# A change to a kernel

A Trainium2 kernel in Tile for eight cores. Each change is traced through the code before it is run; then its result is given, and at the end why.

## The inputs

From the reference program:

~~~python
D_MODEL = 1024
BATCH = 1
SEQ = 512
DEPTH = 1
GRID_W = 64
D_A = D_MODEL
A_BLOCKS = 16
A_BW = D_A // A_BLOCKS
CONV_W = 4
RG_C = 8.0
N_HEADS = 16
HEAD_DIM = 64
D_B = N_HEADS * HEAD_DIM
WIN_R = 8
WIN_C = 16
IN_SPLITS = (D_A, D_A, D_B, D_B, D_B, D_B, D_MODEL, D_MODEL)
IN_COLS = sum(IN_SPLITS)
EPS = 1e-6
kernel_name = "hybrid_rglru_natten_gated_encoder"
_drawn_inputs = setup_float32
def setup_float32(seed: int = 0) -> dict:
    key = jax.random.key(0)
    ks = jax.random.split(key, 26)
    n = lambda k, shp, s: jax.random.normal(k, shp, jnp.float32) * s
    def lam_init(k):
        a0 = jax.random.uniform(k, (DEPTH, D_A), jnp.float32, 0.9, 0.999)
        u = a0 ** (1.0 / RG_C)
        return jnp.log(u) - jnp.log1p(-u)
    return {
        "x": n(ks[0], (BATCH, SEQ, D_MODEL), 1.0),
        "c": n(ks[1], (BATCH, D_MODEL), 1.0),
        "g_pre": 1.0 + n(ks[2], (DEPTH, D_MODEL), 0.02),
        "w_c": n(ks[3], (DEPTH, D_MODEL, 3 * D_MODEL), D_MODEL ** -0.5),
        "b_c": n(ks[4], (DEPTH, 3 * D_MODEL), 0.02),
        "w_in": n(ks[5], (DEPTH, D_MODEL, IN_COLS), D_MODEL ** -0.5),
        "conv_w": n(ks[6], (DEPTH, CONV_W, D_A), CONV_W ** -0.5),
        "conv_b": n(ks[7], (DEPTH, D_A), 0.02),
        "w_r_f": n(ks[8], (DEPTH, A_BLOCKS, A_BW, A_BW), A_BW ** -0.5),
        "b_r_f": n(ks[9], (DEPTH, D_A), 0.02),
        "w_i_f": n(ks[10], (DEPTH, A_BLOCKS, A_BW, A_BW), A_BW ** -0.5),
        "b_i_f": n(ks[11], (DEPTH, D_A), 0.02),
        "lam_f": lam_init(ks[12]),
        "w_r_b": n(ks[13], (DEPTH, A_BLOCKS, A_BW, A_BW), A_BW ** -0.5),
        "b_r_b": n(ks[14], (DEPTH, D_A), 0.02),
        "w_i_b": n(ks[15], (DEPTH, A_BLOCKS, A_BW, A_BW), A_BW ** -0.5),
        "b_i_b": n(ks[16], (DEPTH, D_A), 0.02),
        "lam_b": lam_init(ks[17]),
        "rpb": n(ks[18], (DEPTH, N_HEADS, 2 * WIN_R - 1, 2 * WIN_C - 1), 0.1),
        "w_pa": n(ks[19], (DEPTH, D_A, D_MODEL), D_A ** -0.5),
        "w_pb": n(ks[20], (DEPTH, D_B, D_MODEL), D_B ** -0.5),
        "w_o": n(ks[21], (DEPTH, D_MODEL, D_MODEL), D_MODEL ** -0.5),
        "g_final": 1.0 + n(ks[22], (D_MODEL,), 0.02),
    }
def setup_float32(seed=0):
    import zlib
    import numpy as np
    out = dict(_drawn_inputs(seed))
    spreads = {}
    factors = {'g_pre': 3.217,
     'b_r_f': 41.145,
     'b_i_f': 30.907,
     'b_r_b': 44.594,
     'b_i_b': 30.159,
     'rpb': 8.0,
     'g_final': 7.741}
    for name, (base, spread) in spreads.items():
        noise = np.random.default_rng([zlib.crc32(name.encode()), seed]).standard_normal(out[name].shape)
        drawn = base * np.exp(spread * noise) if base else spread * noise
        out[name] = __import__('jax').numpy.asarray(drawn.astype(out[name].dtype))
    for name, factor in factors.items():
        out[name] = (out[name] * factor).astype(out[name].dtype)
    return out
def setup_inputs():
    return {k: jnp.asarray(v).astype(jnp.bfloat16) for k, v in setup_float32(0).items()}
~~~

## The kernel

This version passes the check below. Lines that stand in the diff are not repeated here, as marked.

~~~python
import numpy as np
import concourse.bass as bass
from concourse import mybir
BF = mybir.dt.bfloat16
F32 = mybir.dt.float32
ACT = mybir.ActivationFunctionType
ALU = mybir.AluOpType
AX = mybir.AxisListType
GROUPS = [list(range(8))]
NEG = -1e30
def input_shard_spec():
    c8 = ("core_a", "core_b", "hbm")
    return {
        "x": (None, c8, None),
        "w_c": (None, None, c8),
        "b_c": (None, c8),
        "conv_w": (None, None, c8),
        "conv_b": (None, c8),
        "w_r_f": (None, c8, None, None),
        "b_r_f": (None, c8),
        "w_i_f": (None, c8, None, None),
        "b_i_f": (None, c8),
        "lam_f": (None, c8),
        "w_r_b": (None, c8, None, None),
        "b_r_b": (None, c8),
        "w_i_b": (None, c8, None, None),
        "b_i_b": (None, c8),
        "lam_b": (None, c8),
        "rpb": (None, c8, None, None),
    }
def _mask_table():
    m = np.full((128, 3, 32), NEG, np.float32)
    for p in range(128):
        cl = 8 * (p // 64) + 7 - p % 8
        for t, lo in enumerate((max(cl, 8), cl, min(cl, 8))):
            m[p, t, lo : lo + 16] = 0.0
    return m.reshape(128, 96)
def kernel(tc, ins, outs):
    nc = tc.nc
    out = outs[0]
    from contextlib import ExitStack
    with ExitStack() as es:
        P = es.enter_context(tc.sbuf_pool(name="sb", bufs=1))
        ps = es.enter_context(tc.psum_pool(name="ps", bufs=3))
# ... lines 45 to 50 stand in the diff
            return ps.tile(list(shape), F32, name=name, tag="acc")
        xs = T([64, 1024], BF, "xs")
# ... lines 53 to 62 stand in the diff
            out=ident[:], in_=ident[:], pattern=[[-1, 128]], compare_op=ALU.is_equal, fill=0.0,
            base=0, channel_multiplier=1,
        )
        one = T([128, 1], F32, "one")
# ... lines 67 to 81 stand in the diff
        w = {s: T([128, 8, 128], BF, f"w_{s}") for s in SEC}
        def load_w(s):
# ... lines 84 to 105 stand in the diff
        nc.scalar.activation(junk[:, 0:640], xs[:, 0:640], ACT.Square, accum_out=ssa[:])
        nc.vector.scalar_tensor_tensor(junk[:, 640:1024], xs[:, 640:1024], 1.0 / 1024, xs[:, 640:1024], ALU.mult,
                                       ALU.mult, accum_out=ssb[:])
# ... lines 109 to 190 stand in the diff
        nc.vector.tensor_tensor(l_m[:], l_m[:], l_n[:], ALU.add)
        for i, f in enumerate((4.0, -4.0, -8.0)):
# ... lines 193 to 199 stand in the diff
        def bias(pr, col, t, w0, n):
            tv = tb[:, 0, 0:1]
            src = bass.AP(tv.tensor, tv.offset + w0, [list(tv.ap[0]), [256, 2], [31, 8], [1, n]])
            nc.vector.tensor_tensor(
                out=bm[:, :, pr, col : col + 8 * n].rearrange("p h (r w) -> p h r w", w=n),
                in0=src,
# ... lines 206 to 229 stand in the diff
            return ap.rearrange("p (r g c) -> p r g c", g=8, c=8)
        def tok(ap, c0, n):
            return ap.rearrange("p (r c) -> p r c", c=64)[:, :, c0 : c0 + n]
        def proj(name, wt_):
            b = bank(f"p_{name}")
            for k in range(8):
                nc.tensor.matmul(b[:], wt_[:, k, :], ht[k][:], start=(k == 0), stop=(k == 7))
            return b
        xap = T([128, 515], BF, "xap")
        nc.gpsimd.memset(xap[:, 0:2], 0.0)
        nc.gpsimd.memset(xap[:, 514:515], 0.0)
        b = proj("xa", w["xa"])
        nc.scalar.activation(xap[:, 2:514], b[:], ACT.Identity)
# ... lines 243 to 262 stand in the diff
        nc.scalar.activation(vT[:, 0:3, :].rearrange("p t (r c) -> p r t c", c=16),
                             tok(b[:], 8, 48).rearrange("p r (t c) -> p r t c", c=16), ACT.Identity)
        nc.vector.tensor_copy(vT[:, 3, :].rearrange("p (g r c) -> p r g c", g=2, c=8), nat(b[:])[:, :, 0:8:7, :])
        VT = ((3, 0), (0, 1), (1, 2), (2, 3))
        ot = ps_o.tile([128, 512], F32, name="ot")
        mx = T([128, 2, 4], F32, "mx")
        rs = T([128, 2, 4], F32, "rs")
        rr = T([128, 2, 4], F32, "rr")
        pe = T([128, 2, 4, 256], BF, "pe")
        pn = T([128, 2, 4, 256], BF, "pn")
        ptT = T([128, 2, 4, 2, 128], BF, "ptT")
        def scores(pr):
            S = []
            for h in range(2):
                S.append(ps_s.tile([128, 2, 256], F32, name="S", tag="S"))
                nc.tensor.matmul(S[h][:].rearrange("p a b -> p (a b)"), ident[:], bm[:, h, pr, :], start=True, stop=True,
                                 skip_group_check=True)
            for i in range(2):
                blk = 2 * pr + i
                if blk == 0:
                    segs = ((0, 0, 8), (128, 8, 16))
                elif blk == 3:
                    segs = ((0, 40, 16), (192, 56, 8))
                else:
                    segs = ((0, 16 * blk - 8, 16), (128, 16 * blk + 8, 16))
                for col, c0, n in segs:
                    for h in range(2):
# ... lines 290 to 318 stand in the diff
                    for h in range(2):
# ... lines 320 to 326 stand in the diff
        z = T([128, 2, 512], F32, "z")
# ... lines 328 to 395 stand in the diff
        for j in range(4):
            for half in range(2):
                nc.tensor.matmul(pg[64 * half : 64 * half + 64, j * 128 : (j + 1) * 128],
                                 gcol[:, 4 * half + j : 4 * half + j + 1].to_broadcast([128, 64]), ident[:],
# ... lines 400 to 412 stand in the diff
        nc.gpsimd.tensor_copy(pair[0:64, 64:128], ident[0:64, 0:64])
        nc.gpsimd.tensor_copy(pair[64:128, 0:64], ident[64:128, 64:128])
        nc.gpsimd.tensor_copy(pair[64:128, 64:128], ident[64:128, 64:128])
        mT = T([128, 8, 64], BF, "mT")
        t1 = T([128, 8, 64], F32, "t1")
        t2 = T([128, 8, 64], F32, "t2")
        for src, wn, tt in ((ybr, "w_pb", t2), (yar, "w_pa", t1)):
            for hf in range(2):
                pp = bank("pp", (128, 4, 64))
                for mm in range(4):
                    for k in range(8):
                        c0 = (4 * hf + mm) * 128
                        nc.tensor.matmul(pp[:, mm, :], wp[wn][:, k, c0 : c0 + 128], src[:, k, :],
                                         start=(k == 0), stop=(k == 7))
                ms = slice(4 * hf, 4 * hf + 4)
                r0 = (4 if tt is t2 else 0) + 2 * hf
                nc.vector.tensor_tensor(tt[:, ms, :], pp[:], sgr[:, r0 : r0 + 2, :, :].rearrange("p r j f -> p (r j) f"),
                                        ALU.mult)
                if tt is t1:
                    nc.vector.tensor_tensor(mT[:, ms, :], t1[:, ms, :], t2[:, ms, :], ALU.add)
        pO = bank("pO")
        for k in range(8):
            for half in range(2):
                nc.tensor.matmul(pO[64 * half : 64 * half + 64, :], mT[:, k, :], wp["w_o"][:, k, 512 * half : 512 * half + 512],
                                 start=(k == 0), stop=(k == 7))
        y1 = T([128, 512], F32, "y1")
        nc.vector.tensor_tensor(y1[:], pO[:], gate[:], ALU.mult)
        y2 = T([128, 512], F32, "y2")
        nc.vector.tensor_tensor(y2[:], y1[:], xr[:], ALU.add)
        ssf = T([128, 1], F32, "ssf")
        junk2 = T([128, 512], F32, "junk2")
        nc.scalar.activation(junk2[:], y2[:], ACT.Square, accum_out=ssf[:])
        pss = bank("pss")
        nc.tensor.matmul(pss[:, 0:1], pair[:], ssf[:], start=True, stop=True)
        sf = T([128, 1], F32, "sf")
        nc.scalar.activation(sf[:], pss[:, 0:1], ACT.Sqrt, scale=1.0 / 1024, bias=eps[:])
        rf = T([128, 1], F32, "rf")
# ... lines 450 to 459 stand in the diff
            (nc.sync, nc.scalar)[half].dma_start(out=out[0, :, c].rearrange("(r t) j -> t r j", t=64), in_=fa[s, :, :])
~~~

## The check

Each version is built for the chip and then run in the instruction-level simulator with its race detector on. The run must end, and the outputs must be finite and agree with the reference within bounds. A version can fail by a data race, a semaphore race, a deadlock, NaN or inf, wrong values, a read of memory that it has not written, or a refusal by the build. The simulator fills memory that was never written with NaN and refuses most reads of bytes that still belong to an earlier tile. Tile gives a tile its slot at its first write; tiles of one tag take their slots in the order in which the code first writes them, while other ready work may be reordered; a deadlock over slots is found when the kernel is built.

## Change 1, to the kernel above

~~~diff
--- before.py
+++ after.py
@@ -45,6 +45,7 @@
         ps_s = es.enter_context(tc.psum_pool(name="ps_s", bufs=2))
         ps_t = es.enter_context(tc.psum_pool(name="ps_t", bufs=2))
         ps_o = es.enter_context(tc.psum_pool(name="ps_o", bufs=1))
+        es.enter_context(tc.manual_schedule())
         def T(shape, dt=F32, name=None):
             return P.tile(shape, dt, name=name)
         def bank(name, shape=(128, 512)):
@@ -53,10 +54,10 @@
         nc.sync.dma_start(out=xs[:], in_=ins["x"][0])
         prm = T([32, 128], BF, "prm")
         nc.scalar.dma_start(out=prm[0:8, :], in_=ins["c"][0].rearrange("(k p) -> k p", p=128))
+        nc.gpsimd.dma_start(out=prm[8:9, :], in_=ins["lam_f"][:, :])
+        nc.gpsimd.dma_start(out=prm[9:10, :], in_=ins["lam_b"][:, :])
         wc = T([128, 8, 384], BF, "wc")
         nc.sync.dma_start(out=wc[:], in_=ins["w_c"][0].rearrange("(k p) n -> p k n", p=128))
-        nc.scalar.dma_start(out=prm[8:16, :], in_=ins["g_pre"][0].rearrange("(k p) -> k p", p=128))
-        nc.scalar.dma_start(out=prm[16:19, :], in_=ins["b_c"][0].rearrange("(k p) -> k p", p=128))
         ident = T([128, 128], BF, "ident")
         nc.gpsimd.memset(ident[:], 1.0)
         nc.gpsimd.affine_select(
@@ -67,15 +68,17 @@
         nc.vector.memset(one[:], 1.0)
         eps = T([128, 1], F32, "eps")
         nc.vector.memset(eps[:], 1e-6)
+        dummy = T([128, 1], F32, "dummy")
+        def table(f):
+            nc.scalar.activation(dummy[:], one[:], f)
+        table(ACT.Sqrt)
         warm = T([128, 512], BF, "warm")
         nc.vector.memset(warm[:], 0.0)
-        dummy = T([128, 1], F32, "dummy")
-        nc.scalar.activation(dummy[:], one[:], ACT.Sqrt)
         def warmup(n):
             b = bank("warm")
             for i in range(n):
                 nc.tensor.matmul(b[:], warm[:, 0:128], warm[:], start=True, stop=True)
-        warmup(6)
+        warmup(4)
         pid = nc.sync.partition_id()
         SEC = {"xa": 0, "za": 1, "q": 2, "k": 3, "v": 4, "zb": 5}
         wv = ins["w_in"][0].rearrange("(k p) n -> p k n", p=128)
@@ -84,22 +87,36 @@
             nc.sync.dma_start(out=w[s][:], in_=wv[:, :, bass.ds(pid * 128 + SEC[s] * 1024, 128)])
         load_w("xa")
         prm2 = T([32, 128], BF, "prm2")
-        nc.gpsimd.dma_start(out=prm2[0:4, :], in_=ins["conv_w"][0])
-        for i, n in enumerate(("conv_b", "lam_f", "lam_b", "b_r_f", "b_i_f", "b_r_b", "b_i_b")):
-            nc.gpsimd.dma_start(out=prm2[4 + i : 5 + i, :], in_=ins[n][:, :])
+        nc.gpsimd.dma_start(out=prm2[8:11, :], in_=ins["b_c"][0].rearrange("(k p) -> k p", p=128))
+        nc.gpsimd.dma_start(out=prm2[0:8, :], in_=ins["g_pre"][0].rearrange("(k p) -> k p", p=128))
         wt = T([128, 4, 64], BF, "wt")
-        for g, n in enumerate(("w_r_f", "w_r_b", "w_i_f", "w_i_b")):
-            nc.sync.dma_start(out=wt[:, g, :], in_=ins[n][0].rearrange("h i j -> (h i) j"))
+        nc.sync.dma_start(out=prm2[11:15, :], in_=ins["conv_w"][0])
+        nc.sync.dma_start(out=prm2[15:16, :], in_=ins["conv_b"][:, :])
+        for i, n in enumerate(("b_r_f", "b_i_f", "b_r_b", "b_i_b")):
+            nc.sync.dma_start(out=prm2[16 + i : 17 + i, :], in_=ins[n][:, :])
+        mtab = nc.inline_tensor(_mask_table(), name="mask_tab")
+        mask = T([128, 3, 32], F32, "mask")
         tb = T([128, 2, 256], BF, "tb")
         nc.vector.memset(tb[:], 0.0)
-        rp = ins["rpb"][0].rearrange("h a b -> (h a b)")
-        for gh in range(2):
-            for h in range(2):
-                src = bass.AP(rp.tensor, rp.offset + h * 465, [[31, 8], [1, 8], [1, 241]])
-                nc.sync.dma_start(out=tb[64 * gh : 64 * gh + 64, h, 8 * gh : 8 * gh + 241], in_=src)
-        mtab = nc.inline_tensor(_mask_table(), name="mask_tab")
-        mask = T([128, 3, 32], F32, "mask")
-        nc.sync.dma_start(out=mask[:].rearrange("p t w -> p (t w)"), in_=mtab[:, :])
+        bd = T([128, 4, 128], BF, "bd")
+        nc.vector.memset(bd[:], 0.0)
+        xn = T([64, 1024], BF, "xn")
+        xta = [T([128, 8, 4, 64], BF, f"xta{i}") for i in range(2)]
+        xt = [T([128, 4, 64], BF, f"xt{i}") for i in range(2)]
+        moda = T([128, 8, 3], F32, "moda")
+        ybr = T([128, 8, 64], BF, "ybr")
+        yar = T([128, 8, 64], BF, "yar")
+        sgr = T([128, 8, 2, 64], BF, "sgr")
+        fa = T([128, 8, 512], BF, "fa")
+        cc = es.enter_context(
+            tc.collective(replica_groups=GROUPS,
+                          shared_outs=[xta[0][:], xta[1][:], moda[:], ybr[:], yar[:], sgr[:], fa[:]], sems=7))
+        def gather(i, dst, src):
+            inc = cc.remote_dma_broadcast_einops(dst, src, remote_sem=cc.sems[i], repeat="R p f -> S p R f")
+            cc.wait_inc(cc.sems[i], inc, acquire=[dst])
+        def a2a(i, dst, src):
+            inc = cc.remote_dma_broadcast_einops(dst, src, remote_sem=cc.sems[i], rearrange="R p S f -> S p R f")
+            cc.wait_inc(cc.sems[i], inc, acquire=[dst])
         junk = T([64, 1024], F32, "junk")
         ssa = T([64, 1], F32, "ssa")
         ssb = T([64, 1], F32, "ssb")
@@ -109,82 +126,98 @@
         nc.vector.tensor_scalar(ssb[:], ssb[:], 1e-6, None, ALU.add)
         sd = T([64, 1], F32, "sd")
         nc.scalar.activation(sd[:], ssa[:], ACT.Sqrt, scale=1.0 / 1024, bias=ssb[:])
+        pt = ps_t.tile([128, 32], BF, name="pt", tag="t")
+        nc.tensor.transpose(pt[:, 0:10], prm[0:10, :], ident[0:10, 0:10])
+        pc = T([128, 16], F32, "pc")
+        nc.vector.tensor_copy(pc[:, 0:10], pt[:, 0:10])
+        th_c = T([128, 8], F32, "th_c")
+        nc.scalar.activation(th_c[:], pc[:, 0:8], ACT.Tanh, scale=0.5)
+        hc = T([128, 8], F32, "hc")
+        nc.vector.tensor_scalar(hc[:], pc[:, 0:8], 0.5, None, ALU.mult)
         rstd = T([64, 1], F32, "rstd")
         nc.vector.reciprocal(rstd[:], sd[:])
-        xn = T([64, 1024], BF, "xn")
-        xta = [T([128, 8, 4, 64], BF, f"xta{i}") for i in range(2)]
-        xt = [T([128, 4, 64], BF, f"xt{i}") for i in range(2)]
         for i in range(2):
             cs = slice(512 * i, 512 * i + 512)
             nc.vector.tensor_scalar(xn[:, cs], xs[:, cs], rstd[:], None, ALU.mult)
+        for i in range(2):
             pxt = ps_t.tile([128, 4, 64], BF, name="pxt", tag="t")
             for k in range(4):
                 c0 = (4 * i + k) * 128
                 nc.tensor.transpose(pxt[:, k, :], xn[:, c0 : c0 + 128], ident[0:64, 0:64])
             nc.vector.tensor_copy(xt[i][:], pxt[:])
-        for i in range(2):
-            with tc.collective(replica_groups=GROUPS, shared_outs=[xta[i][:]], sems=1) as cc:
-                inc = cc.remote_dma_broadcast_einops(
-                    xta[i][:].rearrange("p r k f -> p r (k f)"), xt[i][:].rearrange("p k f -> p (k f)"),
-                    remote_sem=cc.sems[0], repeat="R p f -> S p R f")
-                cc.wait_inc(cc.sems[0], inc, acquire=[xta[i][:]])
-        pt = ps_t.tile([128, 32], BF, name="pt", tag="t")
-        nc.tensor.transpose(pt[:, 0:19], prm[0:19, :], ident[0:19, 0:19])
-        pc = T([128, 32], F32, "pc")
-        nc.vector.tensor_copy(pc[:, 0:19], pt[:, 0:19])
-        th_c = T([128, 8], F32, "th_c")
-        nc.scalar.activation(th_c[:], pc[:, 0:8], ACT.Tanh, scale=0.5)
-        hc = T([128, 8], F32, "hc")
-        nc.vector.tensor_scalar(hc[:], pc[:, 0:8], 0.5, None, ALU.mult)
+            gather(i, xta[i][:].rearrange("p r k f -> p r (k f)"), xt[i][:].rearrange("p k f -> p (k f)"))
         sc = T([128, 8], BF, "sc")
         nc.vector.scalar_tensor_tensor(sc[:], th_c[:], 1.0, hc[:], ALU.add, ALU.mult)
+        pt2 = ps_t.tile([128, 32], BF, name="pt2", tag="t")
         pm = bank("pm")
         for j in range(3):
             for k in range(8):
                 nc.tensor.matmul(pm[:, j : j + 1], wc[:, k, j * 128 : (j + 1) * 128], sc[:, k : k + 1],
                                  start=(k == 0), stop=(k == 7))
+        nc.tensor.transpose(pt2[:, 0:20], prm2[0:20, :], ident[0:20, 0:20])
+        pc2 = T([128, 32], F32, "pc2")
+        nc.vector.tensor_copy(pc2[:, 0:20], pt2[:, 0:20])
         modl = T([128, 3], F32, "modl")
-        nc.vector.tensor_tensor(modl[:], pm[:, 0:3], pc[:, 16:19], ALU.add)
-        moda = T([128, 8, 3], F32, "moda")
-        with tc.collective(replica_groups=GROUPS, shared_outs=[moda[:]], sems=1) as cc:
-            inc = cc.remote_dma_broadcast_einops(moda[:], modl[:], remote_sem=cc.sems[0], repeat="R p f -> S p R f")
-            cc.wait_inc(cc.sems[0], inc, acquire=[moda[:]])
+        nc.vector.tensor_tensor(modl[:], pm[:, 0:3], pc2[:, 8:11], ALU.add)
+        gather(2, moda[:], modl[:])
         mod = moda[:].rearrange("p r f -> p (r f)")
-        warmup(8)
-        def hold(dst, src):
-            nc.vector.tensor_copy(dst, src)
-        hold(w["q"][0:1, 0, 0:1], modl[0:1, 0:1])
-        for s in ("q", "k", "v", "za", "zb"):
-            load_w(s)
-        wg = T([128, 8, 256], BF, "wg")
-        nc.sync.dma_start(out=wg[:], in_=wv[:, :, bass.ds(pid * 256 + 6144, 256)])
-        wp = {n: T([128, 8, 1024], BF, n) for n in ("w_pb", "w_pa", "w_o")}
-        def load_p(n, k, src=None):
-            if src is not None:
-                hold(wp[n][0:1, k, 0:1], src[0:1, 0:1])
-            nc.sync.dma_start(out=wp[n][:, k : k + 2, :],
-                              in_=ins[n][0, 128 * k : 128 * k + 256, :].rearrange("(k p) n -> p k n", p=128))
-        pt2 = ps_t.tile([128, 32], BF, name="pt2", tag="t")
-        nc.tensor.transpose(pt2[:, 0:11], prm2[0:11, :], ident[0:11, 0:11])
-        pc2 = T([128, 16], F32, "pc2")
-        nc.vector.tensor_copy(pc2[:, 0:11], pt2[:, 0:11])
-        dg = T([128, 4, 128], BF, "dg")
-        for j in range(4):
-            nc.vector.tensor_scalar(dg[:, j, :], ident[:], pc2[:, j : j + 1], None, ALU.mult)
-        bd = T([128, 4, 128], BF, "bd")
-        nc.vector.memset(bd[:], 0.0)
-        nc.vector.tensor_copy(bd[0:64, :, 0:64], wt[0:64, :, :])
-        nc.vector.tensor_copy(bd[64:128, :, 64:128], wt[64:128, :, :])
-        hb = T([128, 4], F32, "hb")
-        nc.vector.tensor_scalar(hb[:], pc2[:, 7:11], 0.5, None, ALU.mult)
-        lam = pc2[:, 5:7]
+        warmup(6)
+        lam = pc[:, 8:10]
         l_abs = T([128, 2], F32, "l_abs")
         nc.scalar.activation(l_abs[:], lam, ACT.Abs)
         l_e = T([128, 2], F32, "l_e")
         nc.scalar.activation(l_e[:], l_abs[:], ACT.Exp, scale=-1.0)
         l_n = T([128, 2], F32, "l_n")
         nc.scalar.activation(l_n[:], l_e[:], ACT.Ln, bias=1.0)
-        nc.scalar.activation(dummy[:], one[:], ACT.Exp)
+        table(ACT.Exp)
+        nc.vector.memset(w["q"][0:1, 0, 0:1], 0.0)
+        load_w("q")
+        load_w("k")
+        for g, n in enumerate(("w_r_f", "w_r_b", "w_i_f", "w_i_b")):
+            nc.sync.dma_start(out=wt[:, g, :], in_=ins[n][0].rearrange("h i j -> (h i) j"))
+        load_w("v")
+        rp = ins["rpb"][0].rearrange("h a b -> (h a b)")
+        for gh in range(2):
+            for h in range(2):
+                src = bass.AP(rp.tensor, rp.offset + h * 465, [[31, 8], [1, 8], [1, 241]])
+                nc.sync.dma_start(out=tb[64 * gh : 64 * gh + 64, h, 8 * gh : 8 * gh + 241], in_=src)
+        nc.sync.dma_start(out=mask[:].rearrange("p t w -> p (t w)"), in_=mtab[:, :])
+        load_w("zb")
+        load_w("za")
+        wg = T([128, 8, 256], BF, "wg")
+        nc.sync.dma_start(out=wg[:], in_=wv[:, :, bass.ds(pid * 256 + 6144, 256)])
+        gfin = T([128, 512], BF, "gfin")
+        xr = T([128, 512], BF, "xr")
+        for half in range(2):
+            s = slice(64 * half, 64 * half + 64)
+            c = slice(512 * half, 512 * half + 512)
+            nc.sync.dma_start(out=gfin[s, :], in_=ins["g_final"][c].unsqueeze(0).to_broadcast([64, 512]))
+            nc.sync.dma_start(out=xr[s, :], in_=ins["x"][0, :, c])
+        wp = {n: T([128, 8, 1024], BF, n) for n in ("w_pb", "w_pa", "w_o")}
+        pieces = [(n, k) for n in ("w_pb", "w_pa", "w_o") for k in (0, 2, 4, 6)]
+        def load_p(hold=True):
+            n, k = pieces.pop(0)
+            if hold:
+                nc.vector.memset(wp[n][0:1, k, 0:1], 0.0)
+            nc.sync.dma_start(out=wp[n][:, k : k + 2, :],
+                              in_=ins[n][0, 128 * k : 128 * k + 256, :].rearrange("(k p) n -> p k n", p=128))
+        for _ in range(4):
+            load_p(False)
+        G = T([128, 8], F32, "G")
+        nc.vector.scalar_tensor_tensor(G[:], mod[:, 8:16], 1.0, pc2[:, 0:8], ALU.add, ALU.mult)
+        ht = [T([128, 512], BF, f"ht{k}") for k in range(8)]
+        for k in range(8):
+            o = ht[k][:].rearrange("p (r f) -> p r f", f=64)
+            i = xta[k // 4][:, :, k % 4, :]
+            if k in (1, 3, 6):
+                nc.scalar.activation(o, i, ACT.Identity, scale=G[:, k : k + 1], bias=mod[:, k : k + 1])
+            else:
+                nc.vector.tensor_scalar(o, i, G[:, k : k + 1], mod[:, k : k + 1], ALU.mult, ALU.add)
+        dg = T([128, 4, 128], BF, "dg")
+        for j in range(4):
+            nc.vector.tensor_scalar(dg[:, j, :], ident[:], pc2[:, 11 + j : 12 + j], None, ALU.mult)
+        hb = T([128, 4], F32, "hb")
+        nc.vector.tensor_scalar(hb[:], pc2[:, 16:20], 0.5, None, ALU.mult)
         l_m = T([128, 2], F32, "l_m")
         nc.vector.tensor_scalar(l_m[:], lam, -1.0, 0.0, ALU.mult, ALU.max)
         sp = T([128, 3, 2], F32, "sp")
@@ -193,7 +226,6 @@
             nc.vector.tensor_scalar(sp[:, i, :], l_m[:], f, None, ALU.mult)
         sp4, sp4n, sp8n = (sp[:, i, :] for i in range(3))
         maskb = T([128, 3, 32], BF, "maskb")
-        nc.vector.tensor_copy(maskb[:], mask[:])
         bm = T([128, 2, 2, 512], BF, "bm")
         nc.gpsimd.memset(bm[:, :, 0, 64:128], NEG)
         nc.gpsimd.memset(bm[:, :, 1, 384:448], NEG)
@@ -206,24 +238,6 @@
                 in1=maskb[:, t, w0 : w0 + n].unsqueeze(1).unsqueeze(1).to_broadcast([128, 2, 8, n]),
                 op=ALU.add,
             )
-        bias(0, 0, 0, 8, 8)
-        bias(0, 128, 0, 16, 16)
-        bias(0, 256, 1, 0, 16)
-        bias(0, 384, 1, 16, 16)
-        bias(1, 0, 1, 0, 16)
-        bias(1, 128, 1, 16, 16)
-        bias(1, 256, 2, 0, 16)
-        bias(1, 448, 2, 16, 8)
-        G = T([128, 8], F32, "G")
-        nc.vector.scalar_tensor_tensor(G[:], mod[:, 8:16], 1.0, pc[:, 8:16], ALU.add, ALU.mult)
-        ht = [T([128, 512], BF, f"ht{k}") for k in range(8)]
-        for k in range(8):
-            o = ht[k][:].rearrange("p (r f) -> p r f", f=64)
-            i = xta[k // 4][:, :, k % 4, :]
-            if k in (1, 3, 6):
-                nc.scalar.activation(o, i, ACT.Identity, scale=G[:, k : k + 1], bias=mod[:, k : k + 1])
-            else:
-                nc.vector.tensor_scalar(o, i, G[:, k : k + 1], mod[:, k : k + 1], ALU.mult, ALU.add)
         def rev(ap):
             return ap.rearrange("p (g r c) -> p r g c", g=8, c=8)[:, ::-1, :, ::-1]
         def nat(ap):
@@ -243,20 +257,27 @@
         qt = T([128, 512], BF, "qt")
         b = proj("q", w["q"])
         nc.scalar.activation(rev(qt[:]), nat(b[:]), ACT.Identity, scale=0.125)
+        nc.vector.tensor_copy(bd[0:64, :, 0:64], wt[0:64, :, :])
+        nc.vector.tensor_copy(bd[64:128, :, 64:128], wt[64:128, :, :])
         bc = bank("conv")
         for j in range(4):
             nc.tensor.matmul(bc[:], dg[:, j, :], xap[:, j : j + 512], start=(j == 0), stop=(j == 3))
         xc = T([128, 512], BF, "xc")
-        nc.vector.tensor_scalar(xc[:], bc[:], pc2[:, 4:5], None, ALU.add)
+        nc.vector.tensor_scalar(xc[:], bc[:], pc2[:, 15:16], None, ALU.add)
         kt = T([128, 512], BF, "kt")
         b = proj("k", w["k"])
         nc.vector.tensor_copy(kt[:], b[:])
         tg = T([128, 4, 512], F32, "tg")
         HB = (0, 2, 1, 3)
         for g in range(4):
-            b = bank(f"g{g}")
+            b = bank(f"g{g}") if g < 2 else ps_s.tile([128, 512], F32, name=f"g{g}", tag="S")
             nc.tensor.matmul(b[:], bd[:, g, :], xc[:], start=True, stop=True)
             nc.scalar.activation(tg[:, g, :], b[:], ACT.Tanh, scale=0.5, bias=hb[:, HB[g] : HB[g] + 1])
+        nc.vector.tensor_copy(maskb[:], mask[:])
+        bias(0, 0, 0, 8, 8)
+        bias(0, 128, 0, 16, 16)
+        bias(0, 256, 1, 0, 16)
+        bias(0, 384, 1, 16, 16)
         vs = T([128, 4, 128], BF, "vs")
         vT = T([128, 4, 128], BF, "vT")
         b = proj("v", w["v"])
@@ -290,29 +311,32 @@
                         hs_ = slice(64 * h, 64 * h + 64)
                         nc.tensor.matmul(S[h][:, i, col : col + 8 * n], qt[hs_, 128 * blk : 128 * blk + 128],
                                          tok(kt[hs_, :], c0, n), start=False, stop=True, skip_group_check=True)
-            for h in range(2):
-                bs = slice(2 * pr, 2 * pr + 2)
-                nc.vector.tensor_reduce(mx[:, h, bs], S[h][:], AX.X, ALU.max, negate=True)
-                for i in range(2):
-                    blk = 2 * pr + i
-                    nc.scalar.activation(pe[:, h, blk, :], S[h][:, i, :], ACT.Exp, bias=mx[:, h, blk : blk + 1],
-                                         accum_out=rs[:, h, blk : blk + 1])
-                nc.vector.reciprocal(rr[:, h, bs], rs[:, h, bs])
-                for i in range(2):
-                    blk = 2 * pr + i
-                    nc.vector.tensor_scalar(pn[:, h, blk, :], pe[:, h, blk, :], rr[:, h, blk : blk + 1], 0.5,
-                                            ALU.mult, ALU.mult)
+            return S
+        def rowmax(S, pr, h):
+            nc.vector.tensor_reduce(mx[:, h, 2 * pr : 2 * pr + 2], S[h][:], AX.X, ALU.max, negate=True)
+        def expo(S, pr, h):
+            for i in range(2):
+                blk = 2 * pr + i
+                nc.scalar.activation(pe[:, h, blk, :], S[h][:, i, :], ACT.Exp, bias=mx[:, h, blk : blk + 1],
+                                     accum_out=rs[:, h, blk : blk + 1])
+        def norm(pr, h):
+            bs = slice(2 * pr, 2 * pr + 2)
+            nc.vector.reciprocal(rr[:, h, bs], rs[:, h, bs])
+            for i in range(2):
+                blk = 2 * pr + i
+                nc.vector.tensor_scalar(pn[:, h, blk, :], pe[:, h, blk, :], rr[:, h, blk : blk + 1], 0.5,
+                                        ALU.mult, ALU.mult)
+        def flip(pr, h):
+            pT = ps_t.tile([128, 4, 128], BF, name="pT", tag="t")
+            for i in range(2):
+                for t in range(2):
+                    nc.tensor.transpose(pT[:, 2 * i + t, :], pn[:, h, 2 * pr + i, 128 * t : 128 * t + 128], ident[:])
+            o = ptT[:, h, 2 * pr : 2 * pr + 2, :, :].rearrange("p a b q -> p (a b) q")
+            if h == 0:
+                nc.vector.tensor_copy(o, pT[:])
+            else:
+                nc.scalar.activation(o, pT[:], ACT.Identity)
         def weigh(pr):
-            for h in range(2):
-                pT = ps_t.tile([128, 4, 128], BF, name="pT", tag="t")
-                for i in range(2):
-                    for t in range(2):
-                        nc.tensor.transpose(pT[:, 2 * i + t, :], pn[:, h, 2 * pr + i, 128 * t : 128 * t + 128], ident[:])
-                o = ptT[:, h, 2 * pr : 2 * pr + 2, :, :].rearrange("p a b q -> p (a b) q")
-                if h == 0:
-                    nc.vector.tensor_copy(o, pT[:])
-                else:
-                    nc.scalar.activation(o, pT[:], ACT.Identity)
             for i in range(2):
                 blk = 2 * pr + i
                 for t in range(2):
@@ -320,7 +344,6 @@
                         hs_ = slice(64 * h, 64 * h + 64)
                         nc.tensor.matmul(ot[hs_, blk * 128 : (blk + 1) * 128], vs[:, VT[blk][t], hs_],
                                          ptT[:, h, blk, t, :], start=(t == 0), stop=(t == 1))
-        scores(0)
         a = T([128, 2, 512], F32, "a")
         a2 = T([128, 2, 512], F32, "a2")
         th = T([128, 2, 512], F32, "th")
@@ -328,68 +351,90 @@
         m = T([128, 2, 512], F32, "m")
         u = T([128, 2, 512], F32, "u")
         hs = T([128, 2, 512], F32, "hs")
-        for d in range(2):
+        def decay(d):
             dd = slice(d, d + 1)
             nc.scalar.activation(th[:, d, :], tg[:, d, :], ACT.Tanh, scale=sp4[:, dd], bias=sp4[:, dd])
             nc.scalar.activation(a2[:, d, :], tg[:, d, :], ACT.Exp, scale=sp8n[:, dd], bias=sp8n[:, dd])
+        def decay1(d):
+            dd = slice(d, d + 1)
             nc.scalar.activation(a[:, d, :], tg[:, d, :], ACT.Exp, scale=sp4n[:, dd], bias=sp4n[:, dd])
-        def silu2(s):
-            b = proj(s, w[s])
+        def inject(d):
+            nc.vector.scalar_tensor_tensor(m[:, d, :], tg[:, 2 + d, :], 1.0, xc[:], ALU.add, ALU.mult)
+        def zstep(d):
+            nc.vector.scalar_tensor_tensor(z[:, d, :], a2[:, d, :], 1.0, th[:, d, :], ALU.add, ALU.mult)
+        def silu2(s, b):
             t = T([128, 512], F32, f"t_{s}")
             nc.scalar.activation(t[:], b[:], ACT.Tanh, scale=0.5)
             o = T([128, 512], F32, f"s_{s}")
             nc.vector.scalar_tensor_tensor(o[:], t[:], 1.0, b[:], ALU.add, ALU.mult)
             return o
-        szb = silu2("zb")
+        S0 = scores(0)
+        rowmax(S0, 0, 0)
+        rowmax(S0, 0, 1)
+        inject(0)
+        inject(1)
         pv = ps_t.tile([128, 4, 128], BF, name="pv", tag="t")
         for t in range(4):
             nc.tensor.transpose(pv[:, t, :], vT[:, t, :], ident[:])
+        pzb = proj("zb", w["zb"])
+        expo(S0, 0, 0)
+        expo(S0, 0, 1)
+        norm(0, 0)
         nc.vector.tensor_copy(vs[:], pv[:])
-        scores(1)
+        norm(0, 1)
+        decay(0)
+        bias(1, 0, 1, 0, 16)
+        bias(1, 128, 1, 16, 16)
+        bias(1, 256, 2, 0, 16)
+        bias(1, 448, 2, 16, 8)
+        zstep(0)
+        S1 = scores(1)
+        flip(0, 0)
+        flip(0, 1)
+        load_p()
+        rowmax(S1, 1, 0)
+        rowmax(S1, 1, 1)
+        decay(1)
+        load_p()
+        expo(S1, 1, 0)
+        expo(S1, 1, 1)
+        norm(1, 0)
+        norm(1, 1)
+        zstep(1)
+        load_p()
         weigh(0)
-        sza = silu2("za")
-        for d in range(2):
-            nc.vector.scalar_tensor_tensor(m[:, d, :], tg[:, 2 + d, :], 1.0, xc[:], ALU.add, ALU.mult)
-            nc.vector.scalar_tensor_tensor(z[:, d, :], a2[:, d, :], 1.0, th[:, d, :], ALU.add, ALU.mult)
+        pza = proj("za", w["za"])
+        flip(1, 0)
+        flip(1, 1)
         weigh(1)
-        def a2a(dst, src, name):
-            with tc.collective(replica_groups=GROUPS, shared_outs=[dst], sems=1) as cc:
-                inc = cc.remote_dma_broadcast_einops(dst, src, remote_sem=cc.sems[0], rearrange="R p S f -> S p R f")
-                cc.wait_inc(cc.sems[0], inc, acquire=[dst])
-        def by_row(t):
-            return t[:].rearrange("p (s f) -> p s f", f=64)
+        load_p()
+        szb = silu2("zb", pzb)
+        decay1(0)
+        decay1(1)
         yb = T([128, 512], BF, "yb")
         nc.vector.tensor_tensor(nat(yb[:]), rev(ot[:]), nat(szb[:]), ALU.mult)
-        ybr = T([128, 8, 64], BF, "ybr")
-        a2a(ybr[:], by_row(yb), "ybr")
+        a2a(3, ybr[:], yb[:].rearrange("p (s f) -> p s f", f=64))
+        sza = silu2("za", pza)
+        nc.scalar.activation(z[:], z[:], ACT.Sqrt, scale=1.0 / 16)
+        table(ACT.Sigmoid)
         sg = T([128, 8, 2, 64], BF, "sg")
-        tgg = T([128, 2, 512], F32, "tgg")
         for j in range(2):
             b = proj(f"g_{j}", wg[:, :, 128 * j : 128 * j + 128])
-            nc.scalar.activation(tgg[:, j, :], b[:], ACT.Tanh, scale=0.5)
-            nc.gpsimd.tensor_scalar(sg[:, :, j, :], tgg[:, j, :].rearrange("p (s f) -> p s f", f=64), 0.5, 0.5,
-                                    ALU.mult, ALU.add)
-        sgr = T([128, 8, 2, 64], BF, "sgr")
-        nc.scalar.activation(z[:], z[:], ACT.Sqrt, scale=1.0 / 16)
-        for d in range(2):
-            nc.vector.tensor_tensor(u[:, d, :], z[:, d, :], m[:, d, :], ALU.mult)
+            nc.scalar.activation(sg[:, :, j, :], b[:].rearrange("p (s f) -> p s f", f=64), ACT.Sigmoid)
+        load_p()
+        nc.vector.tensor_tensor(u[:, 0, :], z[:, 0, :], m[:, 0, :], ALU.mult)
         nc.vector.tensor_tensor_scan(hs[:, 0, :], a[:, 0, :], u[:, 0, :], 0.0, ALU.mult, ALU.add)
+        load_p()
+        nc.vector.tensor_tensor(u[:, 1, :], z[:, 1, :], m[:, 1, :], ALU.mult)
         nc.vector.tensor_tensor_scan(hs[:, 1, ::-1], a[:, 1, ::-1], u[:, 1, ::-1], 0.0, ALU.mult, ALU.add)
+        load_p()
         hsum = T([128, 512], F32, "hsum")
         nc.vector.tensor_tensor(hsum[:], hs[:, 0, :], hs[:, 1, :], ALU.add)
         ya = T([128, 512], BF, "ya")
         nc.vector.tensor_tensor(ya[:], hsum[:], sza[:], ALU.mult)
-        yar = T([128, 8, 64], BF, "yar")
-        a2a(yar[:], by_row(ya), "yar")
-        a2a(sgr[:].rearrange("p r j f -> p r (j f)"), sg[:].rearrange("p r j f -> p r (j f)"), "sgr")
-        for k in (0, 2, 4, 6):
-            load_p("w_pb", k)
-        load_p("w_pa", 0, tgg[:, 0, :])
-        for k in (2, 4, 6):
-            load_p("w_pa", k)
-        load_p("w_o", 0, hsum)
-        for k in (2, 4, 6):
-            load_p("w_o", k)
+        a2a(4, yar[:], ya[:].rearrange("p (s f) -> p s f", f=64))
+        a2a(5, sgr[:].rearrange("p r j f -> p r (j f)"), sg[:].rearrange("p r j f -> p r (j f)"))
+        load_p()
         gcol = T([128, 8], BF, "gcol")
         nc.vector.tensor_copy(gcol[:], mod[:, 16:24])
         pg = bank("pg")
@@ -400,13 +445,7 @@
                                  start=True, stop=True)
         gate = T([128, 512], F32, "gate")
         nc.scalar.activation(gate[:], pg[:], ACT.Identity)
-        gfin = T([128, 512], BF, "gfin")
-        xr = T([128, 512], BF, "xr")
-        for half in range(2):
-            s = slice(64 * half, 64 * half + 64)
-            c = slice(512 * half, 512 * half + 512)
-            nc.sync.dma_start(out=gfin[s, :], in_=ins["g_final"][c].unsqueeze(0).to_broadcast([64, 512]))
-            nc.sync.dma_start(out=xr[s, :], in_=ins["x"][0, :, c])
+        table(ACT.Sqrt)
         pair = T([128, 128], F32, "pair")
         nc.gpsimd.memset(pair[:], 0.0)
         nc.gpsimd.tensor_copy(pair[0:64, 0:64], ident[0:64, 0:64])
@@ -450,10 +489,7 @@
         nc.vector.reciprocal(rf[:], sf[:])
         fin = T([128, 512], BF, "fin")
         nc.vector.scalar_tensor_tensor(fin[:], y2[:], rf[:], gfin[:], ALU.mult, ALU.mult)
-        fa = T([128, 8, 512], BF, "fa")
-        with tc.collective(replica_groups=GROUPS, shared_outs=[fa[:]], sems=1) as cc:
-            inc = cc.remote_dma_broadcast_einops(fa[:], fin[:], remote_sem=cc.sems[0], repeat="R p f -> S p R f")
-            cc.wait_inc(cc.sems[0], inc, acquire=[fa[:]])
+        gather(6, fa[:], fin[:])
         for half in range(2):
             s = slice(64 * half, 64 * half + 64)
             c = slice(512 * half, 512 * half + 512)
~~~

### Trace

**Step 1. Hunks in order.**
- `tc.manual_schedule()` is entered after the PSUM pools.
- `prm` holds `c` in rows 0-7, then `lam_f` and `lam_b` in rows 8 and 9.
- `dummy` moves up, `table()` is new, and the first warm-up shrinks to 4.
- `prm2` is relaid over rows 0-19. The loads of `wt`, `tb` and `mask` move, and `bd` is cleared earlier.
- One collective with seven semaphores covers `xta0`, `xta1`, `moda`, `ybr`, `yar`, `sgr`, `fa`. `gather` and `a2a` index them.
- `pt`, `pt2`, `pc`, `pc2` change widths. `lam`, `G`, `dg`, `hb`, `conv_b` read new columns.
- Weight loads are reordered and `load_p` pops a list.
- Gates 2 and 3 use tag "S" in `ps_s`.
- The attention body is split into `rowmax`, `expo`, `norm`, `flip`, `weigh`, and the recurrence into `decay`, `decay1`, `inject`, `zstep`.
- `sg` comes straight from `ACT.Sigmoid`; `tgg` goes.
- `gfin` and `xr` load earlier, and `fa` goes through `gather(6, ...)`.

**Step 2. Parameter columns.** Does each column still mean the same thing? `prm2` receives `g_pre` in 0:8, `b_c` in 8:11, `conv_w` in 11:15, `conv_b` in 15, then `b_r_f, b_i_f, b_r_b, b_i_b` in 16..19. All twenty rows are written before `prm2[0:20, :]` is transposed, so no unwritten row is read.
- `G` reads `pc2[:, 0:8]`; `modl` reads `pc2[:, 8:11]`.
- `dg` j=0 reads column 11 and j=3 reads 14; `xc` adds `pc2[:, 15:16]`.
- `hb` takes 16:20. With `HB = (0, 2, 1, 3)` gate 0 (`w_r_f`) gets `b_r_f`, gate 1 (`w_r_b`) gets column 18, `b_r_b`, gate 2 gets `b_i_f`, gate 3 `b_i_b`.
- `lam = pc[:, 8:10]` is `lam_f, lam_b`, covered by `pc[:, 0:10]`.

The bf16 transposes have 10 and 20 columns. The Trainium skill's PSUM page says 2-byte transposes write in pairs; both counts are even, so no partner is lost.

**Step 3. Tag "acc", three slots.** Fixed order makes one question important: does a first write wait for a reader that stands later behind it? First writes run: warm(0), pm(1), warm(2), xa(0), q(1), conv(2), k(0), g0(1), g1(2), v(0), zb(1), za(2), g_0(0), g_1(1), pg(2), then `pp` four times, `pO` and `pss`.
- `pzb` is long-lived, read only by `silu2("zb", pzb)`. Its slot 1 next goes to g_1, written in the `sg` loop after that call.
- `pza` in slot 2 is read by `silu2("za", pza)`, before `pg`.
- g_0 takes slot 0 from v, whose readers are the printed `vT` copies and others near `proj("v")`, all before `S0`.

No wait points forward.

**Step 4. Tag "S", two slots.** g2 takes slot 0 and g3 slot 1; each is 512 fp32, one bank, the size of `[128, 2, 256]`. Both are read by Tanh before `scores(0)`. S0 then has slots 0 and 1, with last readers `expo(S0, 0, 0)` and `expo(S0, 0, 1)`. `S1 = scores(1)` comes after both. On TensorE the intervening `pv` and `pzb` need neither. The bias matmul with `start=True` opens each S bank, so bits left by a gate are cleared.

**Step 5. Tag "t" and `ot`.** pt(0), pxt0(1), pxt1(0), pt2(1), pv(0), then pT at 1, 0, 1, 0. pt is copied to `pc` before pxt1; pt2 to `pc2` early; `nc.vector.tensor_copy(vs[:], pv[:])` precedes `flip(0, 1)`, which takes slot 0. `flip(1, 0)` follows the copy of `flip(0, 0)`. `ot` has one tile: each block finishes t=0 and t=1 on a half before the next `start=True` clears the bank's bits for those quadrants, so no open sum is lost.

**Step 6. Cross-engine circles under fixed order.** Around `scores(1)`: VectorE runs `norm(0, 0)`, the `vs` copy, `norm(0, 1)`, four `bias(1, ...)`, `zstep(0)`. TensorE has issued `pv` and `pzb` by then. ScalarE runs the exponentials, then `decay(0)`. `zstep(0)` waits on `decay(0)`, which waits on `tg` and `sp`, made earlier. `rowmax(S1, ...)` comes after the two VectorE/ScalarE flip copies, fed by transposes behind `scores(1)`. Each wait names something already written above it.

**Step 7. Producers before readers.** `maskb` is copied after the gate Tanhs and before `bias(0, 0, ...)`; `mask` and `tb` loads are far earlier. `bd` gets its diagonal blocks before the gate matmuls; its `memset` precedes them on VectorE, where Tile adds the waits. `bias(1, ...)` stands before `scores(1)`, with the NEG strips already set by GpSimd. `decay1(0)` and `decay1(1)` write `a` before either scan; `inject` writes `m`, and the whole-`z` Sqrt follows both `zstep` calls. `vs` is filled before `weigh(0)`, and each half of `ptT` is written by its `flip` before the matching `weigh`.

**Step 8. `load_p` count.** Twelve pieces; four go with `load_p(False)`, all of `w_pb`. Calls follow `flip(0, 1)`, `decay(1)`, `zstep(1)`, `weigh(1)`, the `sg` loop, scan 0, scan 1 and `a2a(5, ...)`: eight. The list empties exactly and `w_o` is complete before `pO`. Each hold `memset` writes one element that its DMA then overwrites; Tile tracks that write-after-write.

**Step 9. Collective.** Could shared semaphores mix increments? Indices 0,1 serve `xta`, 2 `moda`, 3 `ybr`, 4 `yar`, 5 `sgr`, 6 `fa`: one transfer each, seven in all. Destinations are separate tiles that no local instruction writes. Each `wait_inc` acquires its `dst` before `ht`, `G`, the output matmuls or the stores read it. Could one core hold another up for ever? Sends have the same order everywhere, and each source depends only on earlier receipts: `xt`, `modl`, `yb`, `ya`, `sg`, `fin`. `yb` needs `ot` and `szb`, not `ybr`. The bodies of `tc.collective` and `manual_schedule` are unseen, so the entry handshake rests on the builder.

**Step 10. Legality and arithmetic.** ScalarE reads `b` in PSUM and writes bf16 `sg` in SBUF, legal. Sigmoid equals the former 0.5·tanh(x/2)+0.5. The table calls write `dummy`, which nothing reads, from `one`, set first. `silu2` reads its bank on ScalarE, then VectorE, joined by `t`. `rowmax` and `expo` share a bank but are joined by `mx`. SBUF loses `tgg` (4 KiB per partition) and gains nothing comparable.

**Step 11. Weighing.** No fault was found. The riskiest new access is the long hold of `pzb` and `pza` in a three-slot tag under a fixed order; it is closed by `szb = silu2("zb", pzb)` and `sza = silu2("za", pza)` standing before the slots' next writers, g_1 and `pg`. What remains open is the builder's handling of one long collective. The forecast is a pass.

Verdict before the run: it passes the check (chance of passing: 82 in 100).

### Result

The version passed the check.

## Why change 1 passed

A near version read memory that it had not written, or went out of bounds:

~~~text
concourse.bass_interp.WorkerFailure: Worker process crashed during simulation: 1 (exit code 1), 2 (exit code 1), 3 (exit code 1), 4 (exit code 1), 5 (exit code 1), 6 (exit code 1), 7 (exit code 1), 8 (exit code 1)
Worker 1 raised RuntimeError: Attempt to read data for sbuf tensor w_o_282 (id: 54) accessed memory that's uninitialized
(The other workers' errors are in this exception's `raised`, and on stderr.)
~~~

From that version to this one:

~~~diff
--- before.py
+++ after.py
@@ -408,4 +408,5 @@
         flip(1, 1)
         weigh(1)
+        load_p()
         szb = silu2("zb", pzb)
         decay1(0)
~~~

The break that lay closest is the hand-counted loading of the output weights. `pieces` holds 3 × 4 = 12 entries, and each `load_p` pops one and loads two `k` slices. `load_p(False)` runs four times and takes all of `w_pb`. The eight remaining entries need eight calls: after `flip(0, 1)`, `decay(1)`, `zstep(1)`, `weigh(1)`, the `sg` loop, the first scan, the second scan and `a2a(5, ...)`. This version has all eight.

The near version lacks only the call after `weigh(1)`, so it makes 4 + 7 = 11. Later calls still pop in order, and the entry left over is `("w_o", 6)`. Neither its DMA nor its hold `memset` runs, so `wp["w_o"][:, 6:8, :]` is never written. The `pO` loop runs `k` from 0 to 7 and reads `wp["w_o"][:, k, ...]`. The message names `w_o_282` as uninitialized. It names no instruction; the reader is likely the `pO` matmul at `k` = 6.

The deciding rule is in the code and the message: every entry must be popped before `pO`, because Tile orders the accesses that exist and supplies no missing load. The passing kernel before the change named each piece, `w_pb` in a loop over `(0, 2, 4, 6)` and `w_pa` and `w_o` each by a call for 0 and a loop over `(2, 4, 6)`, so no count could fall short.

On a chip. No chip run of this version is shown, and a pass in the simulator leaves that open.

The trace in hindsight. The forecast was right. Step 8 decided it: twelve pieces, four early calls and eight placed ones, so "the list empties exactly". Recounted, that holds, and it is the fact the near version breaks by one. No step that the forecast rests on is false. The slot sequences for "acc" and "t", the parameter columns, the seven semaphores and the 4 KiB of `tgg` also recount as stated.

Step 11 ranked the long hold of `pzb` and `pza` as the riskiest access, while the near run failed on the step 8 count; the slot reasoning itself stands. Step 9 left `tc.collective` and `manual_schedule` to the builder, and the pass settles that doubt for the simulator only. Step 3 is wrong in one detail: there are no "others near" `proj("v")`. Every line there is printed, and the only readers of that bank are the ScalarE and VectorE copies into `vT`, so the slot reasoning holds.

To carry over. When named loads are replaced by calls that pop a list, count the calls over the whole kernel against the entries, and find which slice stays unwritten before its first reader if one call is missing.
